# Two-layer transformer trunk with sparse and differential attention and feed-forward blocks

A Trainium2 kernel in Tile, and a series of changes to it. Each change is traced through the code, then its result is given.

Generators run by `Sched` fix a recording order, and every engine call becomes an `Op` whose dependencies come from overlapping tile accesses, plus a `t.pe` chain for matmuls and transposes in one bank. Weights stream over SP into `raw`, become the F32R pair `wh` and `wl`, and feed three matmuls per product; the eight PSUM banks are tagged `mm`, `sc`, `tp` and `pv`. `schedule` simulates five engines: the first scheduled op that touches a tile claims a slot, and the slot returns once all ops on the tile have been scheduled, at their modelled end plus 200 ns. `issue` then emits the ops sorted by `op.start`, with one one-buffer tag per slot, and Tile adds the waits.

## The inputs

The reference program's inputs, by name, type and shape:

~~~text
x: float32 [1, 512, 1024]
w_in: float32 [2, 1024, 7448]
conv_a_w: float32 [2, 3, 512]
diff_lambda: float32 [2, 4, 64]
diff_subln: float32 [2, 128]
nsa_cmp_pos: float32 [2, 2, 32, 64]
nsa_phi_w1: float32 [2, 2, 2048, 128]
nsa_phi_w2: float32 [2, 2, 128, 64]
w_branch: float32 [2, 3, 512, 1024]
w_o: float32 [2, 1024, 1024]
ln1_g: float32 [2, 1024]
ln1_b: float32 [2, 1024]
ffn_w_up: float32 [2, 1024, 5632]
ffn_conv_w: float32 [2, 3, 5632]
ffn_conv_b: float32 [2, 5632]
ffn_w_down: float32 [2, 2816, 1024]
ln2_g: float32 [2, 1024]
ln2_b: float32 [2, 1024]
~~~

## The kernel

This version passes the check below. Parts that the changes do not touch are left out, as marked.

~~~python
import math
from contextlib import ExitStack
import numpy as np
import concourse.bass as bass
import concourse.tile as tile
from concourse import mybir
from concourse._compat import with_exitstack
F32 = mybir.dt.float32
F32R = mybir.dt.float32r
AF = mybir.ActivationFunctionType
ALU = mybir.AluOpType
AX = mybir.AxisListType
S, D, DEPTH, D_FF = 512, 1024, 2, 2816
NFF = D_FF // 128
COLS = dict(a_b=0, a_c=512, a_v=1024, d_q=1536, d_k=2048, d_v=2560, n_q=3072, n_kv=3584, n_g=4352, m_g=4376)
N_CMP, CMP_STRIDE, CMP_BLOCK = 31, 16, 32
ALPHA = (2 * DEPTH) ** 0.25
EPS = 1e-5
SCALE = 0.125
NEG = -1e30
SWAP = list(range(8, 16)) + list(range(0, 8)) + list(range(16, 32))
def _t_block(w, cols):
    return w[:, cols].reshape(-1, 128, len(cols)).transpose(1, 0, 2).reshape(128, -1)
def _k_block(w, k0, k1, c0, c1):
    return w[k0 * 128:k1 * 128, c0:c1].reshape(k1 - k0, 128, c1 - c0).transpose(1, 0, 2).reshape(128, -1)
def _nsa_rows():
    return np.concatenate([np.r_[j * 64:(j + 1) * 64, (j + 4) * 64:(j + 5) * 64] for j in range(4)])
# ... lines 28 to 54 left out
def _consts():
    inv = (np.float32(500000.0) ** (-np.arange(0, 16, 2, dtype=np.float32) / np.float32(16))).astype(np.float32)
    ang = np.arange(S, dtype=np.float32)[:, None] * inv[None, :]
    cos, sin = np.cos(ang).T, np.sin(ang).T
    c = np.ones((128, S), np.float32)
# ... lines 60 to 70 left out
    cv = valid.astype(np.float32).reshape(128, 128)
    ident = np.eye(128, dtype=np.float32)
    kmask = np.zeros((128, 64), np.float32)
    kmask[:64, :32] = kmask[64:, 32:] = 1.0
    vmask = np.zeros((128, 128), np.float32)
    for b in range(4):
        vmask[b * 32:(b + 1) * 32, (b % 2) * 64:(b % 2) * 64 + 64] = 1.0
    return np.ascontiguousarray(np.concatenate([c, s, mask, cm, cv, ident, kmask, vmask], axis=1), dtype=np.float32)
def _smalls(inp, l):
    p = []
    p.append(inp["ffn_conv_w"][l].reshape(3, 44, 128).transpose(2, 1, 0).reshape(128, 132))
    p.append(inp["ffn_conv_b"][l].reshape(44, 128).T)
    p.append(inp["conv_a_w"][l].reshape(3, 4, 128).transpose(2, 1, 0).reshape(128, 12))
    p.append(inp["nsa_cmp_pos"][l].reshape(2, 16, 128).transpose(2, 0, 1).reshape(128, 32))
    p.append(inp["diff_subln"][l].reshape(128, 1))
    p.append(np.broadcast_to(inp["diff_lambda"][l].reshape(1, 256), (128, 256)))
    p.append(np.concatenate([inp["nsa_phi_w2"][l, i] for i in (0, 0, 1, 1)], axis=1))
    return np.concatenate(p, axis=1)
NSM = 12 + 132 + 44 + 32 + 1 + 256 + 256
NCST = 512 * 3 + 128 * 3 + 64 + 128
N_UNITS = 290
DLY = dict(norm=7000, xsplit=1500, t2=8500, gelu=1500, rope=3200, stack=4500, cmp=4500, score=700, soft=3200,
           psplit=1700, pvfree=1800, dsoft=2500, dsoft_n=5, dat=400, dnorm=4500, dscore=1000)
def _dims(side, sizes, known):
    groups, cur = [], None
    for tok in side.replace("(", " ( ").replace(")", " ) ").split():
        if tok == "(":
            cur = []
        elif tok == ")":
            groups.append(cur)
            cur = None
        elif cur is None:
            groups.append([tok])
        else:
            cur.append(tok)
    return groups
def _rearrange(idx, pattern, known):
    lhs, rhs = (_dims(x, None, None) for x in pattern.split("->"))
    assert lhs[0] == ["p"] and rhs[0] == ["p"], pattern
    known = dict(known)
    shape = []
    for g, n in zip(lhs[1:], idx.shape):
        miss = [d for d in g if d not in known]
        if miss:
            known[miss[0]] = n // math.prod(known[d] for d in g if d in known)
        shape += [known[d] for d in g]
    order = [d for g in lhs[1:] for d in g]
    perm = [order.index(d) for g in rhs[1:] for d in g]
    return idx.reshape(shape).transpose(perm).reshape([math.prod(known[d] for d in g) for g in rhs[1:]])
class RTile:
    def __init__(self, pool, shape, dtype, tag, bufs, name):
        self.pool, self.shape, self.dtype, self.tag, self.bufs, self.name = pool, shape, dtype, tag, bufs, name
        self.real, self.writes, self.reads, self.seen = None, [], [], False
        self.slot, self.uses, self.end, self.pe = None, 0, 0.0, None
class RAP:
    def __init__(self, tile_, dtype, part, idx, chain):
        self.tile, self.dtype, self.part, self.idx, self.chain = tile_, dtype, part, idx, chain
    @property
    def shape(self):
        return [self.part[1] - self.part[0], *self.idx.shape]
    def __getitem__(self, key):
        k = key if isinstance(key, tuple) else (key,)
        a, b, _ = k[0].indices(self.part[1] - self.part[0])
        return RAP(self.tile, self.dtype, (self.part[0] + a, self.part[0] + b), self.idx[k[1:]],
                   self.chain + (("__getitem__", (key,), {}),))
    def rearrange(self, pattern, **kw):
        return RAP(self.tile, self.dtype, self.part, _rearrange(self.idx, pattern, kw),
                   self.chain + (("rearrange", (pattern,), kw),))
    def to_broadcast(self, shape):
        return RAP(self.tile, self.dtype, self.part, np.broadcast_to(self.idx, shape[1:]),
                   self.chain + (("to_broadcast", (shape,), {}),))
    def bitcast(self, dtype):
        return RAP(self.tile, dtype, self.part, self.idx, self.chain + (("bitcast", (dtype,), {}),))
    def mask(self):
        m = np.zeros(math.prod(self.tile.shape[1:]), np.uint8)
        m[self.idx.reshape(-1)] = 1
        return int.from_bytes(np.packbits(m).tobytes(), "big")
    def resolve(self):
        t = self.tile
        if t.real is None:
            t.real = t.pool.tile(t.shape, t.dtype, tag=f"{t.tag}_{t.slot}", bufs=1, name=t.name)
        r = t.real
        for m, a, k in self.chain:
            r = getattr(r, m)(*a, **k)
        return r
class Op:
    __slots__ = ("i", "eng", "call", "args", "kw", "cost", "post", "deps", "users", "nwait", "ready", "end", "alloc",
                 "frees", "start", "dma")
class Recorder:
    LAT = {("PE", "PE"): 0, ("ACT", "ACT"): 0, ("DVE", "DVE"): 127, ("POOL", "POOL"): 97, ("ACT", "PE"): 230,
           ("DVE", "PE"): 220, ("POOL", "DVE"): 60}
    DMA_LAT, DMA_RATE = 1900, 330.0
    def __init__(self):
        self.ops, self.masks = [], {}
    def tile(self, pool, shape, dtype, tag, bufs, name):
        t = RTile(pool, shape, dtype, tag, bufs, name)
        n = math.prod(shape[1:])
        return RAP(t, dtype, (0, shape[0]), np.arange(n).reshape(shape[1:]), ())
    def _mask(self, ap):
        key = (tuple(ap.tile.shape), repr(ap.chain))
        if key not in self.masks:
            self.masks[key] = ap.mask()
        return self.masks[key]
    def add(self, eng, name, call, args, kw):
        op = Op()
        op.i, op.eng, op.call, op.args, op.kw = len(self.ops), eng, call, args, kw
        op.deps, op.users, op.alloc, op.frees, op.dma, op.post = {}, [], [], [], 0, 0
        op.cost = self.cost(eng, name, args, kw, op)
        outs = [args[0]] + ([kw["accum_out"]] if kw.get("accum_out") is not None else [])
        ins = list(args[1:]) + [v for k, v in kw.items() if k != "accum_out"]
        for ap in [x for x in ins if isinstance(x, RAP)]:
            m, p = self._mask(ap), ap.part
            for w in ap.tile.writes:
                if w[2][0] < p[1] and p[0] < w[2][1] and w[1] & m:
                    op.deps[w[0].i] = w[0]
            ap.tile.reads.append((op, m, p))
        for ap in [x for x in outs if isinstance(x, RAP)]:
            m, p, t = self._mask(ap), ap.part, ap.tile
            if not t.seen:
                t.seen = True
                op.alloc.append(t)
            for lst in (t.writes, t.reads):
                keep = []
                for a in lst:
                    hit = a[2][0] < p[1] and p[0] < a[2][1] and a[1] & m
                    if hit and a[0] is not op:
                        op.deps[a[0].i] = a[0]
                    if not (hit and p[0] <= a[2][0] and a[2][1] <= p[1] and a[1] | m == m):
                        keep.append(a)
                lst[:] = keep
            t.writes.append((op, m, p))
            if eng == "PE":
                if kw.get("start", True) and t.pe is not None:
                    op.deps[t.pe.i] = t.pe
                t.pe = op
        self.ops.append(op)
        return op
    @staticmethod
    def cost(eng, name, args, kw, op):
        n = math.prod(args[0].shape[1:])
        ptr = sum(isinstance(x, RAP) and math.prod(x.shape[1:]) == 1 for x in (list(args[1:]) + list(kw.values())))
        ptr -= kw.get("accum_out") is not None
        psum = any(isinstance(x, RAP) and x.tile.tag in ("mm", "sc", "tp", "pv") for x in args)
        if name == "dma_start":
            op.dma = math.prod(args[0].shape) * 4
            return 475 if eng == "SP" else 1030
        if eng == "PE":
            if name == "transpose":
                return 109
            b = args[2]
            nb = math.prod(b.shape[1:])
            if b.dtype == F32R:
                return nb / 2.4 + 3 if nb >= 256 else max(110, nb / 0.6)
            return 216 * max(1, nb / 128)
        if eng == "ACT":
            n = math.prod(args[1].shape[1:])
            c = n / 1.2 + (51 if args[1].tile.tag in ("mm", "sc", "tp", "pv") else 93) + 93 * ptr
            return c + 93 * (kw.get("accum_out") is not None)
        if eng == "DVE":
            if name == "memset":
                return 15 + n
            n = max(n, *(math.prod(x.shape[1:]) for x in args[1:] if isinstance(x, RAP))) if len(args) > 1 else n
            if name in ("tensor_copy", "tensor_scalar") and not psum:
                return 68 + n / 1.92 + 61 * (ptr > 0)
            if name == "reciprocal":
                return 68 + 6.3 * n
            return 68 + n / 0.96 + 61 * (ptr > 0 and name == "scalar_tensor_tensor")
        if name == "memset":
            return 36 + 0.84 * n
        if kw.get("op") is ALU.pow:
            return 300 + 165 * n
        return 150 + 2.1 * n
    def schedule(self):
        import heapq
        ops = self.ops
        order = {}
        for op in ops:
            for t in op.alloc:
                order.setdefault((id(t.pool), t.tag), []).append(t)
        for op in ops:
            op.frees = list({id(x.tile): x.tile for x in [*op.args, *op.kw.values()] if isinstance(x, RAP)}.values())
            for tl in op.frees:
                tl.uses += 1
            op.nwait, op.ready = len(op.deps), 0.0
            for d in op.deps.values():
                d.users.append(op)
        free = {k: [(0.0, i) for i in range(v[0].bufs)] for k, v in order.items()}
        head = dict.fromkeys(order, 0)
        engs = ["PE", "ACT", "DVE", "POOL", "SP"]
        idle = dict.fromkeys(engs, 0.0)
        pend = {e: [] for e in engs}
        can = {e: [] for e in engs}
        blocked = {}
        for op in ops:
            if op.nwait == 0:
                heapq.heappush(pend[op.eng], (0.0, op.i))
        t, dma_free, left = 0.0, 0.0, len(ops)
        events = [0.0]
        done = []
        def slots(op):
            need = {}
            for tl in op.frees:
                if tl.slot is not None:
                    continue
                need.setdefault((id(tl.pool), tl.tag), []).append(tl)
            when = 0.0
            for k, tls in need.items():
                h = head[k]
                if any(tl not in tls for tl in order[k][h:h + len(tls)]):
                    return math.inf
                if len(free[k]) < len(tls):
                    return math.inf
                when = max(when, sorted(free[k])[len(tls) - 1][0])
            return when
        while left:
            t = heapq.heappop(events)
            while events and events[0] <= t:
                heapq.heappop(events)
            progress = True
            while progress:
                progress = False
                for e in engs:
                    if idle[e] > t:
                        continue
                    while pend[e] and pend[e][0][0] <= t:
                        heapq.heappush(can[e], heapq.heappop(pend[e])[1])
                    if pend[e]:
                        heapq.heappush(events, pend[e][0][0])
                    skip, got = [], None
                    while can[e]:
                        i = heapq.heappop(can[e])
                        w = slots(ops[i])
                        if w <= t:
                            got = ops[i]
                            break
                        if w < math.inf:
                            heapq.heappush(events, w)
                        skip.append(i)
                        if len(skip) > 40:
                            break
                    for i in skip:
                        heapq.heappush(can[e], i)
                    if got is None:
                        continue
                    op = got
                    progress = True
                    left -= 1
                    op.start = t
                    for tl in op.frees:
                        if tl.slot is not None:
                            continue
                        k = (id(tl.pool), tl.tag)
                        s = min(f for f in free[k] if f[0] <= t)
                        free[k].remove(s)
                        tl.slot = s[1]
                        head[k] += 1
                    idle[e] = t + op.cost
                    op.end = idle[e]
                    if op.dma:
                        dma_free = max(dma_free, idle[e]) + op.dma / self.DMA_RATE
                        op.end = dma_free + self.DMA_LAT
                    heapq.heappush(events, idle[e])
                    for tl in op.frees:
                        tl.uses, tl.end = tl.uses - 1, max(tl.end, op.end)
                        if not tl.uses:
                            free[(id(tl.pool), tl.tag)].append((tl.end + 200, tl.slot))
                            heapq.heappush(events, tl.end + 200)
                    for u in op.users:
                        lat = 60 if op.dma else self.LAT.get((e, u.eng), 150)
                        if e == "PE" and u.eng != "PE":
                            lat = 200
                        u.ready = max(u.ready, op.end + lat)
                        u.nwait -= 1
                        if u.nwait == 0:
                            heapq.heappush(pend[u.eng], (u.ready, u.i))
                            heapq.heappush(events, max(t, u.ready))
            if not events and left:
                raise RuntimeError(f"stuck at {t}, {left} left: " + ", ".join(
                    f"{ops[i].eng} {ops[i].i} {[x.tag for x in ops[i].alloc]}" for e in engs for i in can[e][:3]))
        return max(op.end for op in ops)
    def issue(self):
        for op in sorted(self.ops, key=lambda o: (o.start, o.i)):
            def f(x):
                return x.resolve() if isinstance(x, RAP) else x
            op.call(*[f(x) for x in op.args], **{k: f(v) for k, v in op.kw.items()})
class Engine:
    def __init__(self, rec, eng, real):
        self._rec, self._eng, self._real = rec, eng, real
    def __getattr__(self, name):
        call = getattr(self._real, name)
        return lambda *a, **k: self._rec.add(self._eng, name, call, a, k)
class Event:
    def __init__(self):
        self.t = None
class Sched:
    def __init__(self):
        self.now, self.tasks, self.n = 0.0, [], 0
    def set(self, ev, delay=0.0):
        ev.t = self.now + delay
    def spawn(self, prio, gen):
        self.n += 1
        self.tasks.append([prio, self.n, 0.0, gen])
        self.tasks.sort(key=lambda t: t[:2])
    @staticmethod
    def _ready(t):
        r = t[2].t if isinstance(t[2], Event) else t[2]
        return math.inf if r is None else r
    def run(self):
        while self.tasks:
            t = next((t for t in self.tasks if self._ready(t) <= self.now), None)
            if t is None:
                self.now = min(self._ready(t) for t in self.tasks)
                assert self.now < math.inf, "no task can go on"
                continue
            try:
                y = next(t[3])
                t[2] = y if isinstance(y, Event) else self.now + (y or 0.0)
            except StopIteration:
                self.tasks.remove(t)
@with_exitstack
def trunk(ctx, tc, xT_d, x_d, w_d, cst_d, sm_d, w1_d, gb_d, out_d, order):
    nc = tc.nc
    rec = Recorder()
    V, A, G = Engine(rec, "DVE", nc.vector), Engine(rec, "ACT", nc.scalar), Engine(rec, "POOL", nc.gpsimd)
    T, Y = Engine(rec, "PE", nc.tensor), Engine(rec, "SP", nc.sync)
    mult, add, sub = ALU.mult, ALU.add, ALU.subtract
    sch = Sched()
    LO, HI = slice(0, 64), slice(64, 128)
    TOK = [slice(t * 128, t * 128 + 128) for t in range(4)]
    def pool(name, **kw):
        return ctx.enter_context(tc.tile_pool(name=name, **kw))
    cp = pool("cst", bufs=1)
    sb = pool("sb", bufs=1)
    smp = pool("smp", bufs=4)
    ps = pool("ps", bufs=1, space=bass.MemoryType.PSUM)
    dp = pool("dp", bufs=2, space=bass.MemoryType.DRAM)
    uid = [0]
    class RPool:
        def __init__(self, real):
            self.real = real
        def tile(self, shape, dtype, tag, name, bufs=1):
            return rec.tile(self.real, shape, dtype, tag, bufs, name)
    cp, sb, smp, ps, dp = (RPool(p) for p in (cp, sb, smp, ps, dp))
    def nm(s):
        uid[0] += 1
        return f"{s}_{uid[0]}"
    def big(dt=F32):
        return sb.tile([128, 4, 512], dt, tag="big", bufs=11, name=nm("big"))
    def pt(dt=F32):
        return sb.tile([128, 512], dt, tag="pt", bufs=4, name=nm("pt"))
    def tmp(dt=F32):
        return sb.tile([128, 512], dt, tag="tmp", bufs=14, name=nm("tmp"))
    def small(n=8):
        return smp.tile([128, n], F32, tag=f"s{n}", bufs=6, name=nm("s"))
    def bank(tag):
        return ps.tile([128, 512], F32, tag=tag, bufs=dict(mm=3, sc=2, tp=2, pv=1)[tag], name=nm(tag))
    def mm(o, a, b, start, stop):
        T.matmul(o, a, b, start=start, stop=stop)
        n = math.prod(b.shape[1:])
        if b.dtype == F32R:
            sch.now += n / 2.4 + 3 if n >= 256 else max(107, n / 0.6)
        else:
            sch.now += 214 * max(1, n / 128)
    def tr(o, a):
        T.transpose(o, a, ident)
        sch.now += 109
    def mm3(o, ah, al, bh, bl, start, stop):
        mm(o, ah, bh, start, False)
        mm(o, ah, bl, False, False)
        mm(o, al, bh, False, stop)
    cst = cp.tile([128, NCST], F32, tag="cst", name="cst")
    ropeC, ropeS, mask = cst[:, 0:512], cst[:, 512:1024], cst[:, 1024:1536]
# ... lines 443 to 446 left out
    mhalf = cp.tile([128, 8], F32, tag="mhalf", name="mhalf")
    V.memset(mhalf, -0.5)
    def unit(*key):
        i = len(order)
        order.append(key)
        n = 1024
        if key[1] == "n_v":
            n = 280 * (key[2][1] - key[2][0])
        raw = sb.tile([128, 1024], F32, tag="raw", bufs=3, name=nm("raw"))
        Y.dma_start(raw[:, :n], w_d[i, :, :n])
        wh = sb.tile([128, 1024], F32R, tag="wh", bufs=3, name=nm("wh"))
        wl = sb.tile([128, 1024], F32R, tag="wl", bufs=3, name=nm("wl"))
# ... lines 459 to 461 left out
    def g_mtile(o, w, x, nk=8, off=0, t0=0, t1=S):
        for k in range(nk):
            c = slice(off + k * 128, off + (k + 1) * 128)
            mm3(o[:, t0:t1], w[0][:, c], w[1][:, c], x[0][:, k, t0:t1], x[1][:, k, t0:t1], k == 0, k == nk - 1)
            yield None
    def g_proj(x, *key):
        w = unit(*key)
        o = bank("mm")
        yield from g_mtile(o, w, x)
        return o
    def g_halves(x, evs, keys):
        us = []
        for h in range(2):
            for t in (2 * h, 2 * h + 1):
                yield evs[t]
            for i, key in enumerate(keys):
                if h == 0:
                    w = unit(*key)
                    us.append((bank("mm"), w))
                yield from g_mtile(*us[i], x, t0=h * 256, t1=h * 256 + 256)
        return [o for o, _ in us]
    def split(hi, lo, src, scale=None):
        if scale is None:
            A.activation(hi, src, AF.Copy)
            V.tensor_tensor(lo, src, hi, op=sub)
        else:
            A.activation(hi, src, AF.Copy, scale=scale)
            V.scalar_tensor_tensor(lo, src, scale, hi, op0=mult, op1=sub)
    def rope(o):
        sh, z = tmp(), tmp()
        V.stream_shuffle(sh, o, SWAP)
        V.tensor_tensor(z, o, ropeC, op=mult)
        G.tensor_tensor(sh, sh, ropeS, op=mult)
        V.tensor_tensor(z, z, sh, op=add)
        return z
    def stack_q(z, a0, a1):
        lo = tmp(F32R)
        for a, r in ((a0, LO), (a1, HI)):
            A.activation(a[r], z[r], AF.Copy)
            V.tensor_tensor(lo[r], z[r], a[r], op=sub)
        G.dma_start(a0[HI], lo[LO])
        G.dma_start(a1[LO], lo[HI])
    def stack_k(z, h0, h1, l0, l1):
        for h, lo, r, o in ((h0, l0, LO, HI), (h1, l1, HI, LO)):
            A.activation(h[r], z[r], AF.Copy)
            V.tensor_tensor(lo[r], z[r], h[r], op=sub)
            G.dma_start(h[o], h[r])
            G.dma_start(lo[o], lo[r])
    def softmax(o, n, mx, sums):
        e = tmp()
        V.tensor_tensor_reduce(e[:, :n], o[:, :n], mask[:, 512 - n:512], op0=add, op1=ALU.min,
                               scale=-SCALE, scalar=3e38, accum_out=mx)
        A.activation(e[:, :n], e[:, :n], AF.Exp, bias=mx, scale=-1.0, accum_out=sums)
        return e
    def rsqrt(v, n):
        r, o = small(n), small(n)
        G.tensor_scalar(r, v, EPS, None, op0=add)
        G.tensor_tensor(o, r, mhalf[:, :n], op=ALU.pow)
        return o
    def new_x():
        return (sb.tile([128, 8, 512], F32R, tag="xh", bufs=1, name=nm("xh")),
                sb.tile([128, 8, 512], F32R, tag="xl", bufs=1, name=nm("xl")))
    def g_tok_norm(l, kind, nk, lhs, res_d, gi, last):
        r, st = [], []
        for t in range(4):
# ... lines 527 to 530 left out
            st.append(smp.tile([128, 2, 6], F32, tag="st", bufs=4, name=nm("st")))
# ... lines 532 to 536 left out
        res = None if last else dp.tile([S, D], F32, tag="res", bufs=2, name=nm("res"))
        dst = out_d if last else res
        evs = [Event() for _ in range(4)]
        def g_norm(t):
# ... lines 541 to 544 left out
            for h in range(2):
# ... lines 546 to 549 left out
                Y.dma_start(dst[TOK[t], h * 512:h * 512 + 512], x)
            if last:
                return
            yield DLY["norm"]
# ... lines 554 to 563 left out
        for n in range(2):
            o = [bank(b) for b in (("mm", "mm", "mm", "sc") if n == 0 else ("sc", "pv", "mm", "mm"))]
            def part(u, w, t):
                for kk in range(2):
                    k = 2 * u + kk
                    c = slice(kk * 512, kk * 512 + 512)
                    lh, ll = lhs(k)
                    mm3(o[t], lh[:, TOK[t]], ll[:, TOK[t]], w[0][:, c], w[1][:, c], k == 0, k == nk - 1)
# ... lines 572 to 576 left out
            for t in range(4):
# ... lines 578 to 581 left out
                if n == 1:
                    if t == 0 and not last:
                        nx[0] = new_x()
                    sch.spawn(0, g_norm(t))
                yield None
        return nx[0], evs, res
    def g_layers():
        X = new_x()
        for h in range(2):
            for kk in range(0, 8, 2):
                rv = tmp().rearrange("p (k t) -> p k t", k=2)
                c = slice(h * 256, h * 256 + 256)
                (Y if h == 0 else G).dma_start(rv, xT_d[:, kk:kk + 2, c])
                A.activation(X[0][:, kk:kk + 2, c], rv, AF.Copy)
                V.tensor_tensor(X[1][:, kk:kk + 2, c], rv, X[0][:, kk:kk + 2, c], op=sub)
        evs = [Event() for _ in range(4)]
        for e in evs:
            sch.set(e)
        res_d = x_d
        for l in range(DEPTH):
            X, evs, res_d = yield from g_layer(l, X, evs, res_d)
    def g_layer(l, X, evs, res_d):
# ... lines 604 to 606 left out
        smf = cp.tile([128, 176], F32, tag="smf", name=nm("smf"))
        G.dma_start(smf, sm_d[l, :, 0:176])
        sm = cp.tile([128, NSM - 176], F32, tag="sm", name=nm("sm"))
# ... lines 610 to 618 left out
        merged = [None, None]
        queue, state = [], dict(lock=False, busy=False, end=False)
        def g_fill():
            while queue or not state["end"]:
                if state["lock"] or not queue:
                    yield 300
                    continue
                state["busy"] = True
                yield from queue.pop(0)
                state["busy"] = False
        def g_lock():
            state["lock"] = True
            while state["busy"]:
                yield 300
# ... lines 633 to 669 left out
        kcc = cp.tile([128, 64], F32, tag="kcc", name=nm("kcc"))
        vch = cp.tile([128, 128], F32R, tag="vch", name=nm("vch"))
        vcl = cp.tile([128, 128], F32R, tag="vcl", name=nm("vcl"))
        ev_kcc, ev_vcc = Event(), Event()
        def nsa_k(o, b):
            stack_k(rope(o), kst[0][:, b], kst[1][:, b], kst[0][:, 2 + b], kst[1][:, 2 + b])
        def g_compress(i, z):
# ... lines 677 to 682 left out
            w1 = [sb.tile([128, 1024], F32, tag="raw", bufs=3, name=nm("w1")) for _ in range(2)]
# ... lines 684 to 697 left out
            hid = cp.tile([128, 2, 2, 32], F32, tag="hid", bufs=2, name=nm("hid"))
# ... lines 699 to 707 left out
            else:
                mm(o[:, 0:128], hid.rearrange("p a g n -> p (a g n)"), w2d[:, 1], True, True)
                vcc = tmp()[:, :128]
                V.tensor_tensor(vcc, o[:, 0:128], vmask, op=mult)
# ... lines 712 to 723 left out
        neglam = cp.tile([128, 1], F32, tag="neglam", bufs=2, name=nm("neglam"))
        V.tensor_tensor(neglam, le[:, 1:2], le[:, 0:1], op=sub)
        V.tensor_scalar(neglam, neglam, -lam_init, None, op0=add)
        gsub = cp.tile([128, 1], F32, tag="gsub", bufs=2, name=nm("gsub"))
# ... lines 728 to 737 left out
        gate = cp.tile([128, 4, 24], F32, tag="gate", name=nm("gate"))
# ... lines 739 to 757 left out
        def g_cmp(j, z):
# ... lines 759 to 762 left out
            for t in range(4):
                mm(o[:, t * 64:t * 64 + 64], z[:, TOK[t]], kcc, True, True)
            cs = tmp()
            c4 = cs[:, :256].rearrange("p (t g n) -> p t g n", t=4, g=2)
# ... lines 767 to 770 left out
            mx, sums = small(8), small(8)
            V.tensor_reduce(mx, c3, axis=AX.X, op=ALU.max)
            V.tensor_tensor(c3, c3, mx[:, :, None].to_broadcast([128, 8, 32]), op=sub)
            A.activation(cs[:, :256], cs[:, :256], AF.Exp, scale=SCALE)
# ... lines 775 to 795 left out
        ev_nsa, ev_ns = Event(), Event()
        probs = [None] * len(units)
        def g_nsa_scores():
            for e in ev_q:
                yield e
            for u, (qt, g, b) in enumerate(units):
                if u >= 2:
                    yield ev_b[u - 2]
                n = (qt + 1) * 128
                nn = max(n, 256)
                es, mx, sums = [], small(4), small(4)
                for j in range(4):
                    o = bank("sc")
                    mm(o[:, :nn], qst[g][:, j, TOK[qt]], kst[g][:, b, :nn], True, False)
                    mm(o[:, :nn], qst[g][:, j, TOK[qt]], kst[g][:, 2 + b, :nn], False, True)
                    es.append(softmax(o, n, mx[:, j:j + 1], sums[:, j:j + 1]))
                    if j:
# ... lines 813 to 815 left out
                for j in range(4):
                    if j % 2:
                        V.tensor_scalar(es[j][:, :n], es[j][:, :n], sums[:, j:j + 1], None, op0=mult)
                    else:
                        A.activation(es[j][:, :n], es[j][:, :n], AF.Copy, scale=sums[:, j:j + 1])
                probs[u] = es
                sch.set(ev_s[u], DLY["soft"])
            sch.set(ev_ns)
        def g_nsa_out():
# ... lines 825 to 827 left out
            for u, (qt, g, b) in enumerate(units):
                yield ev_s[u]
                if g == 0 and b == 0:
                    pv = bank("pv")
                    r = slice((qt % 2) * 64, (qt % 2) * 64 + 64)
                    mm3(pv, vch[r], vcl[r], cpt[r, qt // 2], cpt[r, 2 + qt // 2], True, False)
                es = probs[u]
                pend = []
                def out(kt, ph, pl):
                    w = [v[:, kt, b, g * 64:g * 64 + 128] for v in vflat]
                    mm3(pv, w[0], w[1], ph, pl, False, g == 1 and b == 1 and kt == qt)
                for kt in range(qt + 1):
                    tp = bank("tp")
# ... lines 841 to 845 left out
                    if kt == qt:
                        sch.set(ev_b[u])
                    if len(pend) > 1:
                        t0, *a = pend.pop(0)
                        yield max(0.0, t0 - sch.now)
                        out(*a)
                t0, *a = pend.pop(0)
                yield max(0.0, t0 - sch.now)
                out(*a)
                if g == 1 and b == 1:
                    split(yc[0][:, :, TOK[qt]], yc[1][:, :, TOK[qt]], pv.rearrange("p (j q) -> p j q", j=4))
                    yield DLY["pvfree"]
# ... lines 858 to 867 left out
        def g_diff_proj(h):
            a = [tmp(F32R), tmp(F32R)]
            stack_q(rope((yield from g_proj(X, l, "d_q", h))), a[0], a[1])
            k = big(F32R)
            stack_k(rope((yield from g_proj(X, l, "d_k", h))), k[:, 0], k[:, 1], k[:, 2], k[:, 3])
            qk[h] = (a, k)
            sch.set(ev_d[h], DLY["rope"] + DLY["stack"])
        def g_diff_scores():
            seq = [(h, qt) for h in range(4) for qt in (3, 2, 1, 0)]
            for i, (h, qt) in enumerate(seq):
# ... lines 878 to 882 left out
                n = (qt + 1) * 128
                nn = max(n, 256)
                e, mx, sums = [], small(2), small(2)
                for m in range(2):
                    o = bank("sc")
                    mm(o[:, :nn], a[m][:, TOK[qt]], k[:, m, :nn], True, False)
                    mm(o[:, :nn], a[m][:, TOK[qt]], k[:, 2 + m, :nn], False, True)
                    e.append(softmax(o, n, mx[:, m:m + 1], sums[:, m:m + 1]))
                V.reciprocal(sums, sums)
# ... lines 892 to 916 left out
        def g_diff_out():
            sch.set(ev_pv)
            for h in range(4):
                pv = None
                for qt in (3, 2, 1, 0):
# ... lines 922 to 929 left out
                    yield DLY["dat"] + n * 1.0
                    if pv is None:
                        yield ev_pv
                        pv = bank("pv")
# ... lines 934 to 952 left out
        for t in range(4):
            A.activation(dv[:, t], o[t], AF.Copy)
        state["lock"] = False
        queue.extend(g_gate(0, m) for m in range(8))
        queue.extend(g_gate(2, m) for m in range(8))
        queue.extend(g_gate(1, m, ev_yb if m == 0 else None) for m in range(8))
        state["end"] = True
        sch.spawn(1, g_diff_scores())
        sch.spawn(0, g_diff_out())
# ... lines 962 to 971 left out
        X, evs, res_d = yield from g_tok_norm(
            l, "w_o", 8, lambda k: (mh[k // 4][:, k % 4], ml[k // 4][:, k % 4]), res_d, 0, False)
        hb = []
        def conv_ffn(i, oa, ou):
# ... lines 976 to 986 left out
            split(hb[-1][:, s], hb[-1][:, s + 1], c[0])
        o0, o1, o2 = yield from g_halves(X, evs, [(l, "w_up", 0, 0), (l, "w_up", 1, 0), (l, "w_up", 0, 1)])
        conv_ffn(0, o0, o1)
        for i in range(1, NFF):
            oa = o2 if i == 1 else (yield from g_proj(X, l, "w_up", 0, i))
            ou = yield from g_proj(X, l, "w_up", 1, i)
            conv_ffn(i, oa, ou)
        return (yield from g_tok_norm(
            l, "w_dn", NFF, lambda k: (hb[k // 2][:, 2 * (k % 2)], hb[k // 2][:, 2 * (k % 2) + 1]), res_d, 1,
            l == DEPTH - 1))
    sch.spawn(5, g_layers())
    sch.run()
    rec.schedule()
    with tc.manual_schedule():
        rec.issue()
def kernel(**inputs):
    import concourse.bacc as bacc
    from concourse.bass_utils import run_bass_kernel_spmd
    inp = {k: np.asarray(v) for k, v in inputs.items()}
    x = np.ascontiguousarray(inp["x"][0])
    arrays = {
        "in_xT_dram": x.T.reshape(8, 128, S).transpose(1, 0, 2),
        "in_x_dram": x,
        "in_w_dram": None,
        "in_cst_dram": _consts(),
        "in_sm_dram": np.stack([_smalls(inp, l) for l in range(DEPTH)]),
        "in_w1_dram": inp["nsa_phi_w1"].reshape(DEPTH, 2, 16, 128, 128).transpose(0, 1, 3, 2, 4).reshape(DEPTH, 2, 128, 2048),
        "in_gb_dram": np.broadcast_to(
            np.stack([inp[k] for k in ("ln1_g", "ln1_b", "ln2_g", "ln2_b")], axis=1)[:, :, None, :], (DEPTH, 4, 128, D)),
    }
    w = np.zeros((N_UNITS, 128, 1024), np.float32)
    arrays["in_w_dram"] = w
    arrays = {k: np.ascontiguousarray(v) for k, v in arrays.items()}
    nc = bacc.Bacc("TRN2", target_bir_lowering=False, num_devices=1)
    args = [nc.dram_tensor(k, v.shape, mybir.dt.from_np(v.dtype), kind="ExternalInput").ap() for k, v in arrays.items()]
    args.append(nc.dram_tensor("out_0_dram", (S, D), F32, kind="ExternalOutput").ap())
    order = []
    with tile.TileContext(nc) as tc:
        trunk(tc, *args, order)
    assert len(order) == N_UNITS, len(order)
    for i, key in enumerate(order):
        b = _block(inp, key)
        arrays["in_w_dram"][i, :, :b.shape[1]] = b
    r = run_bass_kernel_spmd(nc, [arrays], core_ids=[0])
    return r.results[0]["out_0_dram"].reshape(1, S, D)
~~~

## The check

Each version is built for the chip and then run in the instruction-level simulator with its race detector on. The run must end, and the outputs must be finite and agree with the reference within bounds. A version can fail by a data race (a PSUM bank conflict among them), a semaphore race, a deadlock, NaN or inf, wrong values, a read of memory that it has not written, or a refusal by the build. The simulator fills memory that was never written with NaN and refuses most reads of bytes that still belong to an earlier tile. Tile gives a tile its slot at its first write; tiles of one tag take their slots in the order in which the code first writes them, while other ready work may be reordered; a deadlock over slots is found when the kernel is built.

## Change 1, to the kernel above

~~~diff
--- before.py
+++ after.py
@@ -120,8 +120,7 @@
 class RTile:
     def __init__(self, pool, shape, dtype, tag, bufs, name):
         self.pool, self.shape, self.dtype, self.tag, self.bufs, self.name = pool, shape, dtype, tag, bufs, name
-        self.real, self.writes, self.reads, self.seen = None, [], [], False
-        self.slot, self.uses, self.end, self.pe = None, 0, 0.0, None
+        self.real, self.writes, self.reads, self.last, self.seen = None, [], [], None, False
 class RAP:
     def __init__(self, tile_, dtype, part, idx, chain):
         self.tile, self.dtype, self.part, self.idx, self.chain = tile_, dtype, part, idx, chain
@@ -148,7 +147,7 @@
     def resolve(self):
         t = self.tile
         if t.real is None:
-            t.real = t.pool.tile(t.shape, t.dtype, tag=f"{t.tag}_{t.slot}", bufs=1, name=t.name)
+            t.real = t.pool.tile(t.shape, t.dtype, tag=t.tag, bufs=t.bufs, name=t.name)
         r = t.real
         for m, a, k in self.chain:
             r = getattr(r, m)(*a, **k)
@@ -184,6 +183,7 @@
                 if w[2][0] < p[1] and p[0] < w[2][1] and w[1] & m:
                     op.deps[w[0].i] = w[0]
             ap.tile.reads.append((op, m, p))
+            ap.tile.last = op
         for ap in [x for x in outs if isinstance(x, RAP)]:
             m, p, t = self._mask(ap), ap.part, ap.tile
             if not t.seen:
@@ -199,10 +199,7 @@
                         keep.append(a)
                 lst[:] = keep
             t.writes.append((op, m, p))
-            if eng == "PE":
-                if kw.get("start", True) and t.pe is not None:
-                    op.deps[t.pe.i] = t.pe
-                t.pe = op
+            t.last = op
         self.ops.append(op)
         return op
     @staticmethod
@@ -248,13 +245,13 @@
             for t in op.alloc:
                 order.setdefault((id(t.pool), t.tag), []).append(t)
         for op in ops:
-            op.frees = list({id(x.tile): x.tile for x in [*op.args, *op.kw.values()] if isinstance(x, RAP)}.values())
-            for tl in op.frees:
-                tl.uses += 1
+            for x in list(op.args) + list(op.kw.values()):
+                if isinstance(x, RAP) and x.tile.last is op and x.tile not in op.frees:
+                    op.frees.append(x.tile)
             op.nwait, op.ready = len(op.deps), 0.0
             for d in op.deps.values():
                 d.users.append(op)
-        free = {k: [(0.0, i) for i in range(v[0].bufs)] for k, v in order.items()}
+        free = {k: [0.0] * v[0].bufs for k, v in order.items()}
         head = dict.fromkeys(order, 0)
         engs = ["PE", "ACT", "DVE", "POOL", "SP"]
         idle = dict.fromkeys(engs, 0.0)
@@ -269,18 +266,16 @@
         done = []
         def slots(op):
             need = {}
-            for tl in op.frees:
-                if tl.slot is not None:
-                    continue
+            for tl in op.alloc:
                 need.setdefault((id(tl.pool), tl.tag), []).append(tl)
             when = 0.0
             for k, tls in need.items():
                 h = head[k]
-                if any(tl not in tls for tl in order[k][h:h + len(tls)]):
+                if order[k][h:h + len(tls)] != tls:
                     return math.inf
                 if len(free[k]) < len(tls):
                     return math.inf
-                when = max(when, sorted(free[k])[len(tls) - 1][0])
+                when = max(when, sorted(free[k])[len(tls) - 1])
             return when
         while left:
             t = heapq.heappop(events)
@@ -299,7 +294,7 @@
                     skip, got = [], None
                     while can[e]:
                         i = heapq.heappop(can[e])
-                        w = slots(ops[i])
+                        w = slots(ops[i]) if ops[i].alloc else 0.0
                         if w <= t:
                             got = ops[i]
                             break
@@ -316,13 +311,9 @@
                     progress = True
                     left -= 1
                     op.start = t
-                    for tl in op.frees:
-                        if tl.slot is not None:
-                            continue
+                    for tl in op.alloc:
                         k = (id(tl.pool), tl.tag)
-                        s = min(f for f in free[k] if f[0] <= t)
-                        free[k].remove(s)
-                        tl.slot = s[1]
+                        free[k].remove(min(free[k]))
                         head[k] += 1
                     idle[e] = t + op.cost
                     op.end = idle[e]
@@ -331,10 +322,7 @@
                         op.end = dma_free + self.DMA_LAT
                     heapq.heappush(events, idle[e])
                     for tl in op.frees:
-                        tl.uses, tl.end = tl.uses - 1, max(tl.end, op.end)
-                        if not tl.uses:
-                            free[(id(tl.pool), tl.tag)].append((tl.end + 200, tl.slot))
-                            heapq.heappush(events, tl.end + 200)
+                        heapq.heappush(free[(id(tl.pool), tl.tag)], op.end + 200)
                     for u in op.users:
                         lat = 60 if op.dma else self.LAT.get((e, u.eng), 150)
                         if e == "PE" and u.eng != "PE":
@@ -996,7 +984,7 @@
             l == DEPTH - 1))
     sch.spawn(5, g_layers())
     sch.run()
-    rec.schedule()
+    print("scheduled", rec.schedule())
     with tc.manual_schedule():
         rec.issue()
 def kernel(**inputs):
~~~

The change drops recorded slot numbers and use counts, allocates at a tile's first recorded writer, frees at `t.last`, removes the `t.pe` dependency, and lets `resolve` pass `t.tag` and `t.bufs`. Two things are to be checked: whether no access to a tile starts before its allocating op or after its `t.last` op, and whether a `start=True` matmul stays behind unfinished groups in its bank.

`_consts` makes `ident` 128 wide, a `tp` bank has 512 columns, and `ph` and `pl` must cover `pv`'s 512 columns for the four tiles of `es`. So a `tp` tile takes four transposes on disjoint columns. Only the first is in `op.alloc`. With `t.pe` gone nothing ties the others to it, and `slots(ops[i]) if ops[i].alloc else 0.0` starts them without a slot while the first sits in `skip`. If one ACT op reads its 512 columns, a filled tile gives its slot back at least 200 + 478 + 200 = 878 ns after its last transpose; seven transposes cost 763 ns. So PE can receive parts of tiles A, B and C before A's first transpose.

`tc.manual_schedule()` makes PE issue its transposes and matmuls in the order in which `issue` emits them. A and B hold the two `tp` slots, C waits for one, and A and B need transposes queued behind C. Matmuls reading `wh` stand there too, so the three `raw` slots stay held and SP stops.

In `g_halves`, columns 0:256 and 256:512 have also lost their order, a second fault. The circle is met first, while slots are given out.

Verdict: it deadlocks.

Result: the version deadlocked.

~~~text
DeadlockException: Deadlock detected!
Tile raw_399_1251 (needed by I-1252, InstDMACopy from kernel.py::343) is waiting for a slot of tag 'raw' of pool 'sb' (bufs=3); all of that tag's slots are held by raw_298_832, raw_329_891, raw_369_1001.
Tile tp_177_1032 (needed by I-1033, InstMatmult from kernel.py::343) is waiting for a slot of tag 'tp' of pool 'ps' (bufs=2); all of that tag's slots are held by tp_169_1027, tp_172_1030.
If the tiles on a line above must be live at the same time, raise bufs= for their tag or give some of them another tag.
  line 1012, in kernel: with tile.TileContext(nc) as tc:
~~~

## Change 2, to the kernel above

This one passes the check and is taken as given; some later changes start from it.

~~~diff
--- before.py
+++ after.py
@@ -299,7 +299,7 @@
                     skip, got = [], None
                     while can[e]:
                         i = heapq.heappop(can[e])
-                        w = slots(ops[i])
+                        w = slots(ops[i]) if ops[i].alloc else 0.0
                         if w <= t:
                             got = ops[i]
                             break
@@ -316,11 +316,9 @@
                     progress = True
                     left -= 1
                     op.start = t
-                    for tl in op.frees:
-                        if tl.slot is not None:
-                            continue
+                    for tl in op.alloc:
                         k = (id(tl.pool), tl.tag)
-                        s = min(f for f in free[k] if f[0] <= t)
+                        s = min(free[k])
                         free[k].remove(s)
                         tl.slot = s[1]
                         head[k] += 1
~~~

## Change 3, to the kernel above

~~~diff
--- before.py
+++ after.py
@@ -331,10 +331,7 @@
                         op.end = dma_free + self.DMA_LAT
                     heapq.heappush(events, idle[e])
                     for tl in op.frees:
-                        tl.uses, tl.end = tl.uses - 1, max(tl.end, op.end)
-                        if not tl.uses:
-                            free[(id(tl.pool), tl.tag)].append((tl.end + 200, tl.slot))
-                            heapq.heappush(events, tl.end + 200)
+                        free[(id(tl.pool), tl.tag)].append((op.end + 200, tl.slot))
                     for u in op.users:
                         lat = 60 if op.dma else self.LAT.get((e, u.eng), 150)
                         if e == "PE" and u.eng != "PE":
@@ -996,7 +993,7 @@
             l == DEPTH - 1))
     sch.spawn(5, g_layers())
     sch.run()
-    rec.schedule()
+    print("scheduled", rec.schedule())
     with tc.manual_schedule():
         rec.issue()
 def kernel(**inputs):
~~~

The change replaces the counted release with an append to `free` for every tile of `op.frees` on every op, without a wake-up event, and prints the schedule length. Two things are to be checked: whether each slot enters `free` once only, after the last op on its tile, and whether `events` still holds a time at which every blocked op is looked at again.

Every op now appends `(op.end + 200, tl.slot)` for each tile in `op.frees`, which holds every tile the op touches. A softmax `e` enters `free` after `V.tensor_tensor_reduce`, again after `A.activation`, again after its scaling. A slot is thus offered straight after the first write. Take `smf`, one slot, the feed-forward convolution weights. Layer 1's `G.dma_start(smf, sm_d[l, :, 0:176])` has no recorded input, so POOL, when idle, can start it from 200 ns after the end of layer 0's load, long before layer 0's feed-forward part.

Tile counts the real readers, so that DMA waits on POOL for the only slot. `tc.manual_schedule()` makes POOL issue its instructions in the order in which `issue` emits them, and layer 0's `G.tensor_tensor(sh, sh, ropeS, op=mult)` stands behind. Without `rope` there is no attention, no feed-forward, no last read of `smf`, no release: the circle is closed. `hid` and `raw` slots are handed out early by the same append.

Wake-ups hold. An append comes with `progress = True`, so idle engines are scanned again, a finite `w` goes into `events`, and busy engines have `idle[e]` there.

Verdict: it deadlocks.

Result: the version deadlocked.

~~~text
DeadlockException: Deadlock detected!
Tile hid_1371_81 (needed by I-82, InstMemset from kernel.py::352) is waiting for a slot of tag 'hid_0' of pool 'cst' (bufs=1); all of that tag's slots are held by hid_62_77.
Tile smf_1315_116 (needed by I-117, InstDMACopy from kernel.py::352) is waiting for a slot of tag 'smf_0' of pool 'cst' (bufs=1); all of that tag's slots are held by smf_11_89.
Tile raw_44_123 (needed by I-124, InstDMACopy from kernel.py::352) is waiting for a slot of tag 'raw_0' of pool 'sb' (bufs=1); all of that tag's slots are held by raw_13_93.
If the tiles on a line above must be live at the same time, raise bufs= for their tag or give some of them another tag.
  line 1021, in kernel: with tile.TileContext(nc) as tc:
~~~

## Change 4, on top of change 2

~~~diff
--- before.py
+++ after.py
@@ -121,7 +121,7 @@
     def __init__(self, pool, shape, dtype, tag, bufs, name):
         self.pool, self.shape, self.dtype, self.tag, self.bufs, self.name = pool, shape, dtype, tag, bufs, name
         self.real, self.writes, self.reads, self.seen = None, [], [], False
-        self.slot, self.uses, self.end, self.pe = None, 0, 0.0, None
+        self.slot, self.uses, self.end = 0, 0, 0.0
 class RAP:
     def __init__(self, tile_, dtype, part, idx, chain):
         self.tile, self.dtype, self.part, self.idx, self.chain = tile_, dtype, part, idx, chain
@@ -199,10 +199,6 @@
                         keep.append(a)
                 lst[:] = keep
             t.writes.append((op, m, p))
-            if eng == "PE":
-                if kw.get("start", True) and t.pe is not None:
-                    op.deps[t.pe.i] = t.pe
-                t.pe = op
         self.ops.append(op)
         return op
     @staticmethod
@@ -269,14 +265,12 @@
         done = []
         def slots(op):
             need = {}
-            for tl in op.frees:
-                if tl.slot is not None:
-                    continue
+            for tl in op.alloc:
                 need.setdefault((id(tl.pool), tl.tag), []).append(tl)
             when = 0.0
             for k, tls in need.items():
                 h = head[k]
-                if any(tl not in tls for tl in order[k][h:h + len(tls)]):
+                if order[k][h:h + len(tls)] != tls:
                     return math.inf
                 if len(free[k]) < len(tls):
                     return math.inf
@@ -994,7 +988,7 @@
             l == DEPTH - 1))
     sch.spawn(5, g_layers())
     sch.run()
-    rec.schedule()
+    print("scheduled", rec.schedule())
     with tc.manual_schedule():
         rec.issue()
 def kernel(**inputs):
~~~

The change starts `slot` at 0, removes the `t.pe` dependency between matmuls, and makes `slots` examine only `op.alloc` with an exact order comparison. Two things are to be checked: whether a `start=True` matmul into part of a bank stays behind unfinished accumulation elsewhere in that bank, and whether every op touching a tile starts after the op that allocates its slot.

`g_halves` records a group on columns 0:256 of a bank, then a second on 256:512. The masks are disjoint, and only `op.deps[t.pe.i] = t.pe` held the second `start=True` back. The Trainium skill's PSUM page says such a start clears the written bits of the whole 2 KiB bank, so an open first group would lose its sum. That fault concerns banks already given; slots stop the build first.

`pv` spans four heads of 128 queries, so `ph` and `pl` need four 128-column transposes per `tp` tile. One is in `op.alloc`; the other three have disjoint masks and no dependency on it. When the first finds no slot it goes to `skip`, and the others, with empty `alloc`, get `0.0` and start. PE's order can become parts of A, parts of B, a part of C, then A's first transpose.

`tp` has two slots, so C is later numbered with A's or B's. In `issue`, C's write waits for that one-buffer tag, whose holder still needs a transpose behind C on PE. Nothing moves. Matmuls reading `wh` queue behind as well, `raw` tiles stay held, and SP waits too.

Verdict: it deadlocks.

Result: the version deadlocked.

~~~text
DeadlockException: Deadlock detected!
Tile raw_399_1251 (needed by I-1252, InstDMACopy from kernel.py::347) is waiting for a slot of tag 'raw_2' of pool 'sb' (bufs=1); all of that tag's slots are held by raw_298_832.
Tile tp_177_1032 (needed by I-1033, InstMatmult from kernel.py::347) is waiting for a slot of tag 'tp_0' of pool 'ps' (bufs=1); all of that tag's slots are held by tp_169_1027.
If the tiles on a line above must be live at the same time, raise bufs= for their tag or give some of them another tag.
  line 1016, in kernel: with tile.TileContext(nc) as tc:
~~~

## Change 5, on top of change 2

~~~diff
--- before.py
+++ after.py
@@ -120,8 +120,7 @@
 class RTile:
     def __init__(self, pool, shape, dtype, tag, bufs, name):
         self.pool, self.shape, self.dtype, self.tag, self.bufs, self.name = pool, shape, dtype, tag, bufs, name
-        self.real, self.writes, self.reads, self.seen = None, [], [], False
-        self.slot, self.uses, self.end, self.pe = None, 0, 0.0, None
+        self.real, self.writes, self.reads, self.last, self.seen = None, [], [], None, False
 class RAP:
     def __init__(self, tile_, dtype, part, idx, chain):
         self.tile, self.dtype, self.part, self.idx, self.chain = tile_, dtype, part, idx, chain
@@ -184,6 +183,7 @@
                 if w[2][0] < p[1] and p[0] < w[2][1] and w[1] & m:
                     op.deps[w[0].i] = w[0]
             ap.tile.reads.append((op, m, p))
+            ap.tile.last = op
         for ap in [x for x in outs if isinstance(x, RAP)]:
             m, p, t = self._mask(ap), ap.part, ap.tile
             if not t.seen:
@@ -199,10 +199,7 @@
                         keep.append(a)
                 lst[:] = keep
             t.writes.append((op, m, p))
-            if eng == "PE":
-                if kw.get("start", True) and t.pe is not None:
-                    op.deps[t.pe.i] = t.pe
-                t.pe = op
+            t.last = op
         self.ops.append(op)
         return op
     @staticmethod
@@ -248,9 +245,9 @@
             for t in op.alloc:
                 order.setdefault((id(t.pool), t.tag), []).append(t)
         for op in ops:
-            op.frees = list({id(x.tile): x.tile for x in [*op.args, *op.kw.values()] if isinstance(x, RAP)}.values())
-            for tl in op.frees:
-                tl.uses += 1
+            for x in list(op.args) + list(op.kw.values()):
+                if isinstance(x, RAP) and x.tile.last is op and x.tile not in op.frees:
+                    op.frees.append(x.tile)
             op.nwait, op.ready = len(op.deps), 0.0
             for d in op.deps.values():
                 d.users.append(op)
@@ -269,14 +266,12 @@
         done = []
         def slots(op):
             need = {}
-            for tl in op.frees:
-                if tl.slot is not None:
-                    continue
+            for tl in op.alloc:
                 need.setdefault((id(tl.pool), tl.tag), []).append(tl)
             when = 0.0
             for k, tls in need.items():
                 h = head[k]
-                if any(tl not in tls for tl in order[k][h:h + len(tls)]):
+                if order[k][h:h + len(tls)] != tls:
                     return math.inf
                 if len(free[k]) < len(tls):
                     return math.inf
@@ -329,10 +324,7 @@
                         op.end = dma_free + self.DMA_LAT
                     heapq.heappush(events, idle[e])
                     for tl in op.frees:
-                        tl.uses, tl.end = tl.uses - 1, max(tl.end, op.end)
-                        if not tl.uses:
-                            free[(id(tl.pool), tl.tag)].append((tl.end + 200, tl.slot))
-                            heapq.heappush(events, tl.end + 200)
+                        free[(id(tl.pool), tl.tag)].append((op.end + 200, tl.slot))
                     for u in op.users:
                         lat = 60 if op.dma else self.LAT.get((e, u.eng), 150)
                         if e == "PE" and u.eng != "PE":
@@ -994,7 +986,7 @@
             l == DEPTH - 1))
     sch.spawn(5, g_layers())
     sch.run()
-    rec.schedule()
+    print("scheduled", rec.schedule())
     with tc.manual_schedule():
         rec.issue()
 def kernel(**inputs):
~~~

The change frees a tile at its last recorded op instead of by use count, removes the `t.pe` dependency and the `slot` initialiser, and bases `slots` on `op.alloc`. Two things are to be checked: whether the `last` op of each tile starts after all its other accesses, and whether a `start=True` matmul stays behind unfinished accumulation groups in its bank.

In `g_halves` a unit's `wh` and `wl` are read by the matmuls on columns 0:256 and again by those on 256:512, and `last` of each is among the final two matmuls of the second half. The two halves write disjoint masks, so with `t.pe` removed no dependency puts `last` after the first half. The same gap frees a `start=True` on 256:512 from an open group on 0:256. Both places are faults, one of early release and one of sums.

What stops the build first is the missing `t.pe` dependency together with the inherited `if ops[i].alloc else 0.0`. A `tp` bank takes four 128-column transposes, since `ph` and `pl` fill `pv`'s 512 columns. Only the recorded first asks for a slot. While it waits in `skip`, the other three start, and so do those of the next tiles.

`issue` can then give PE parts of A, B and C before A's first transpose. Two slots exist, so C carries the number of A or B. C waits for that holder, and the holder waits for a transpose queued behind C. Matmuls reading `wh` are stuck there as well, so `raw` slots stay held and SP stops.

Verdict: it deadlocks.

Result: the version deadlocked.

~~~text
DeadlockException: Deadlock detected!
Tile raw_399_1251 (needed by I-1252, InstDMACopy from kernel.py::345) is waiting for a slot of tag 'raw_2' of pool 'sb' (bufs=1); all of that tag's slots are held by raw_298_832.
Tile tp_177_1032 (needed by I-1033, InstMatmult from kernel.py::345) is waiting for a slot of tag 'tp_0' of pool 'ps' (bufs=1); all of that tag's slots are held by tp_169_1027.
If the tiles on a line above must be live at the same time, raise bufs= for their tag or give some of them another tag.
  line 1014, in kernel: with tile.TileContext(nc) as tc:
~~~

## Change 6, to the kernel above

~~~diff
--- before.py
+++ after.py
@@ -148,7 +148,7 @@
     def resolve(self):
         t = self.tile
         if t.real is None:
-            t.real = t.pool.tile(t.shape, t.dtype, tag=f"{t.tag}_{t.slot}", bufs=1, name=t.name)
+            t.real = t.pool.tile(t.shape, t.dtype, tag=t.tag, bufs=t.bufs, name=t.name)
         r = t.real
         for m, a, k in self.chain:
             r = getattr(r, m)(*a, **k)
~~~

The change makes `resolve` request each tile under its plain tag with `t.bufs` buffers, in place of a one-buffer tag per scheduled slot. Two things are to be checked: whether the slot given at each first write belongs to a tile whose accesses were all issued earlier, even where tiles of a tag are released out of order, and whether `bufs` is the same for all tiles of a tag.

In `schedule`, an op touching a tile with `tl.slot is None` starts only when `slots` finds an entry of `free[k]` no later than `t`. An entry returns only when `tl.uses` reaches 0, so every op on the old tile has been scheduled and started before `t`. `issue` sorts by `(o.start, o.i)`, hence all those accesses are emitted before the new tile's first write. At that write, at most `bufs - 1` earlier tiles of the tag have accesses still to come. Which of them was released first does not matter: a third `tp` tile needs one of two slots, and either earlier tile may supply it. No write waits on an access emitted behind it.

`bank` reads one dictionary: 3 + 2 + 2 + 1 = 8 banks of 2 KiB, the whole PSUM. `big` always passes 11, `tmp` 14, `pt` 4, `small` 6, and `raw` is 3 both in `unit` and in `g_compress`. Tiles of these tags have equal bytes per partition, so the slots number and weigh what the per-slot tags did, and nothing overflows.

Verdict: it passes the check.

Result: the version passed the check.
